# A change to a kernel

A Trainium2 kernel in raw Bass. Each change is traced through the code before it is run; then its result is given, and at the end why.

## The inputs

From the reference program:

~~~python
D_MODEL = 1024
BATCH = 1
SEQ = 256
DEPTH = 1
D_POOL = D_MODEL // 2
POOL_WINDOWS = (2, 4, 8, 16)
N_POOL_GROUPS = len(POOL_WINDOWS)
POOL_GROUP_DIM = D_POOL // N_POOL_GROUPS
V_HEAD_DIM = 64
N_HEADS = (D_MODEL // 2) // V_HEAD_DIM
D_ATTN = N_HEADS * V_HEAD_DIM
D_MIX = D_POOL + D_ATTN
QK_NOPE_DIM = 64
QK_ROPE_DIM = 32
QK_DIM = QK_NOPE_DIM + QK_ROPE_DIM
Q_LORA_RANK = D_MODEL // 4
KV_LORA_RANK = D_MODEL // 8
ROPE_THETA = 10000.0
Q_BLOCK = 128
D_IN_PROJ = D_POOL + Q_LORA_RANK + KV_LORA_RANK + QK_ROPE_DIM
N_EXPERTS = 32
TOP_K = 4
D_EXPERT = D_MODEL
SWIGLU_ALPHA = 1.702
SWIGLU_LIMIT = 7.0
MOE_BLOCK = 128
RMS_EPS = 1e-6
HEAD_DIM = 64
N_HEADS_2 = D_MODEL // HEAD_DIM
ML_HEADS = N_HEADS_2 // 4
FOX_HEADS = (N_HEADS_2 - ML_HEADS) // 2
MOBA_HEADS = N_HEADS_2 - ML_HEADS - FOX_HEADS
FOX_W = FOX_HEADS * HEAD_DIM
ML_W = ML_HEADS * HEAD_DIM
MOBA_W = MOBA_HEADS * HEAD_DIM
ML_CHUNK = 64
ML_CONV = 4
MOBA_BLOCK = 256
MOBA_TOPK = 3
ALIBI_MAX = 8.0
def setup_inputs(seed=0):
    out = dict(first_inputs(seed))
    for name, value in second_inputs(seed + 1).items():
        if name != "x":
            out[name + "_2"] = value
    return out
def setup_inputs(seed=0):
    import zlib
    import numpy as np
    out = dict(_drawn_inputs(seed))
    spreads = {}
    factors = {'b_gate_up': 8.0,
     'b_down': 8.0,
     'b_ada_2': 5.238,
     'norm1_g_2': 8.0,
     'norm2_g_2': 8.0,
     'fox_f_bias_2': 8.0,
     'fox_q_g_2': 8.0,
     'fox_k_g_2': 8.0,
     'ml_conv_b_2': 64.0,
     'ml_i_bias_2': 64.0,
     'ml_f_bias_2': 8.0,
     'ml_h_g_2': 53.041,
     'moba_q_g_2': 8.0,
     'moba_k_g_2': 8.0}
    for name, (base, spread) in spreads.items():
        noise = np.random.default_rng([zlib.crc32(name.encode()), seed]).standard_normal(out[name].shape)
        drawn = base * np.exp(spread * noise) if base else spread * noise
        out[name] = __import__('jax').numpy.asarray(drawn.astype(out[name].dtype))
    for name, factor in factors.items():
        out[name] = (out[name] * factor).astype(out[name].dtype)
    return out
~~~

## The kernel

This version passes the check below. Parts that the changes do not touch are left out, as marked.

~~~python
from contextlib import ExitStack
import concourse.bass as bass
from concourse import mybir
F32 = mybir.dt.float32
BF16 = mybir.dt.bfloat16
I32 = mybir.dt.int32
ALU = mybir.AluOpType
ACT = mybir.ActivationFunctionType
AX = mybir.AxisListType
P = 128
D = 1024
T = 256
NT = T // P
KD = D // P
# ... lines 15 to 40 left out
D_FF = 2816
FT = D_FF // P
SLOTS, SLOT = 12, 2048
CW = SLOT // KD
def split(n, w):
    return [(a, min(w, n - a)) for a in range(0, n, w)]
IN1_CHUNKS = sorted(split(IN1, CW), key=lambda c: (c[0] < D_POOL, c[0]))
IN2_W = -(-IN2 // (-(-IN2 // CW) * 16)) * 16
# ... lines 49 to 52 left out
IN2_CHUNKS = [split(IN2, IN2_W)[i] for i in IN2_ORDER]
# ... lines 54 to 58 left out
ADA_CHUNKS = [(g, k) for g in range(3) for k in range(KD)]
PAIRS = D_FF // CW
# ... lines 61 to 68 left out
N_GU2 = N_OUT2 + 4
N_DN2 = N_GU2 + 2 * PAIRS
N_END = N_DN2 + FT // 2
# ... lines 72 to 78 left out
VEC_ROWS = {}
_at = 0
for _name, _n in (("c_2", 8), ("g_attn_norm", 8), ("g_q_a", 2), ("g_kv_a", 1), ("pool_scale", 4), ("b_pool", 4),
                  ("g_out_pool", 4), ("norm1_g_2", 8), ("norm2_g_2", 8), ("g_ffn_norm", 8), ("g_out_attn", 4), ("ml_conv_w_2", 16), ("ml_conv_b_2", 4), ("ml_h_g_2", 2),
                  ("fox_q_g_2", 1), ("fox_k_g_2", 1), ("moba_q_g_2", 1), ("moba_k_g_2", 1)):
    VEC_ROWS[_name] = (_at, _n)
    _at += _n
NVEC = _at
VEC_FIRST = list(VEC_ROWS)[:7]
NVEC_FIRST = VEC_ROWS["norm1_g_2"][0]
CONST = {}
VEC_DMAS = len(VEC_ROWS) - len(VEC_FIRST) + 4
_at = 0
for _name, _n in (("ident", P), ("ones", P), ("tri_inc", P), ("tri_exc", P), ("mask", P), ("iota", PASSES * P),
                  ("slope", NT * MOBA), ("bias_row", 16), ("inv", HALF), ("pass_expert", 96), ("pass_block", 96), ("pass_floor", 96),
                  ("pass_rank", 16), ("pick", EXPERTS + 1)):
    CONST[_name] = (_at, _n)
    _at += _n
NCONST = _at
CONST_FIRST = 2 * P
STAT_W = (2, 4, 4, 2, 2, 2, 48, 8, 2)
STAT_AT = [sum(STAT_W[:i]) for i in range(len(STAT_W))]
NSTAT = sum(STAT_W)
S_ATTN, S_LAT, S_MIX, S_FFN, S_FINAL, S_NORM1, S_HEADS, S_ML, S_NORM2 = range(9)
SIGNALS = """x0_in x1_in const_in const2_in band_in vec_in vec_a_in vec2_in pos_in wpool_in bias14_in gfin_in bada_in bgu_in bdown_in router_in
brouter_in vec_turned vec_cols vec2_turned vec2_cols c_ready rows_ready rows_turned cols_dve cols_act proj_kept
lat_rows lat_turned lat_cols qkv_kept trig_arg trig_ready q_roped k_roped qk_turned q_cols k_cols
diff_done diff_kept mixed_done pooled_kept pool_sq pool_sum pool_cols ada_kept mod_turned mod_cols
out_half x_added scores_done rowmax_ready probs_ready smat_ready probs_turned pt_kept pv_done o_free att_rows att_turned att_cols
pool_steps up_steps o_up_steps o_steps parts_done parts_kept logits_done shifted exp_ready routed ranks_done
lists_ready bias_split
picked sel_ready selb_ready seld_ready gathered xg_ready clipped sig_ready act_ready act_turned actt_ready yb_ready
sel_turned selt_ready scattered
o_loaded o_picked o_gathered o_xg o_gu o_clipped o_sig o_act o_act_turned o_actt o_down o_yb o_sel_turned
# ... lines 113 to 119 stand in the diff
    def step(self, ins):
        self.n += 1
        ins.then_inc(self.own, 1)
        self.eng.wait_ge(self.own, self.n)
    def tell(self, ins, name):
        self.told[name] = self.told.get(name, 0) + 1
        ins.then_inc(self.signals[name], 1)
        self.eng.wait_ge(self.signals[name], self.told[name])
def two_blocks(nc, ins, consts, band, out):
    with ExitStack() as ctx:
        def sb(name, shape, dt=F32):
            return ctx.enter_context(nc.sbuf_tensor(name, shape, dt))
        def sem(name):
            return ctx.enter_context(nc.semaphore(name))
        ring = sb("ring", [P, SLOTS, SLOT])
        x_sb = sb("x_sb", [P, NT, D])
        rows = sb("rows", [P, NT, D])
        cols = sb("cols", [P, KD, T])
        work = sb("work", [P, 7488])
        qk = sb("qk", [P, 16, T])
        probs = sb("probs", [P, 2, 384])
        probs_flat = probs[:, :, :].rearrange("p a b -> p (a b)")
        pt = sb("pt", [P, 2, 384])
        mod = sb("mod", [P, 3, 512])
        gfin = sb("gfin", [P, D])
        gate_b = sb("gate_b", [P, D])
        bdown_b = sb("bdown_b", [96, D], BF16)
        cst = sb("cst", [P, NCONST])
        vec = sb("vec", [NVEC, P])
        vcol = sb("vcol", [P, NVEC])
        modc = sb("modc", [P, 48])
        modg = sb("modg", [P, 16])
        c_rep = sb("c_rep", [P, KD, 32])
        wide = sb("wide", [P, 1036])
        router = sb("router", [P, KD, EXPERTS])
# ... lines 155 to 172 left out
        PS = ctx.enter_context(nc.psum_tensor("PS", [P, 8, 512], F32))
        sig = {name: sem(name) for name in SIGNALS}
        landed = [sem(f"slot{i}_landed") for i in range(SLOTS)]
        chunk_used = sem("chunk_used")
# ... lines 177 to 184 left out
        ident, ones = const("ident"), const("ones")
# ... lines 186 to 190 left out
        k_rows = rows[:, :, 0:HEADS * QK].rearrange("p t (h n) -> p t h n", h=HEADS)
        lat_rows = pt[:, :, 0:384]
        lat = cols[:, 0:3, :]
# ... lines 194 to 201 left out
        att = rows[:, :, 0:512]
        sel_g = work[:, 0:128].rearrange("p (t s) -> p t s", t=NT)
        sel_s = work[:, 128:384].rearrange("p (t s) -> p t s", t=NT)
        sel_t = work[:, 384:640]
        xg = work[:, 640:1152].rearrange("p (k s) -> p k s", k=KD)
        g_min, act_buf, sg, act_t, yb = (work[:, a:a + 512] for a in range(1152, 1152 + 5 * 512, 512))
        u_clip = work[:, 3712:4224]
        sel_b = work[0:96, 4224:4256].bitcast(BF16)
        sel_d = work[0:96, 4256:4288].bitcast(BF16)
        lg = work[:, 6304:6376].rearrange("p (t e) -> p t e", t=NT)
        lr = work[:, 6376:6448].rearrange("p (t e) -> p t e", t=NT)
        top = work[:, 6448:6464].rearrange("p (t e) -> p t e", t=NT)
        logit_parts = work[:, 7000:7000 + T]
        chosen = work[:, 6464:6528].rearrange("p (t e) -> p t e", t=NT)
        gexp = work[:, 6528:6592].rearrange("p (t e) -> p t e", t=NT)
        small = work[:, 6592:6720]
        lr_row, list_f = work[0:1, 7296:7392], work[0:1, 7392:7440]
        list_eq, list_w = (qk[0:1, a:a + 6, :].rearrange("p a b -> p (a b)").rearrange("p (j i) -> p j i", j=16)
                           for a in (0, 6))
        bias_b = wide[0:96, 0:1024].bitcast(BF16)
        bdown_f = gate_b[0:96, :]
        z_rows = [cols[:, 4 * t:4 * t + 4, :].rearrange("p a b -> p (a b)") for t in range(NT)]
        proj = work[:, 0:NT * IN2].rearrange("p (t n) -> p t n", t=NT)
        tail = work[:, NT * IN2:7488]
        bias_r = tail[:, 0:T // 2].bitcast(BF16)
        bias_p = tail[:, 128:224].rearrange("p (t h) -> p t h", t=NT)
        bias_bf = tail[:, 224:240].bitcast(BF16).rearrange("p (t h) -> p t h", t=NT)
        bias_c = tail[:, 256:288].rearrange("p (t h) -> p t h", t=NT)
        logf, fg, cum = (tail[:, a:a + 20].rearrange("p (t h) -> p t h", t=NT) for a in (288, 308, 328))
        ml_e = tail[:, 348:732]
        guard, den = (tail[:, a:a + 8].rearrange("p (h t) -> p h t", t=NT) for a in (732, 740))
        rinv = tail[:, 748:764].rearrange("p (h t) -> p h t", t=NT)
        sq_buf = [rows[:, b, 0:768] for b in range(2)]
# ... lines 235 to 241 stand in the diff
            return PS[:, b, :]
        def by_rows(w, r0, n_cols, tiles):
            return w[r0:r0 + tiles * P, :].rearrange("(k p) n -> p k n", p=P)
        def chunk_source(n):
            if n in ADA_OF:
                g, k = ADA_OF[n]
                return ins["w_ada_2"][0][k * P:(k + 1) * P, g * SLOT:(g + 1) * SLOT].rearrange(
                    "(k p) n -> p k n", p=P), 1, SLOT
            if n < N_QB:
                a, w = IN1_CHUNKS[n - N_IN1]
                return ins["w_in"][0][:, a:a + w].rearrange("(k p) n -> p k n", p=P), KD, w
            if n == N_QB:
                return ins["w_q_b"][0].rearrange("(k p) n -> p k n", p=P), 2, HEADS * QK
            if n == N_KVB:
                return ins["w_kv_b"][0].rearrange("(k p) n -> p k n", p=P), 1, 1024
            if n < N_MOE:
                return by_rows(ins["w_out"][0], (n - N_OUT1) * 2 * P, D, 2), 2, D
            n_ = n
            if n_ < N_OUT2:
                a, w = IN2_CHUNKS[n_ - N_IN2]
                return ins["w_in_2"][0][:, a:a + w].rearrange("(k p) n -> p k n", p=P), KD, w
            if n_ < N_GU2:
                return by_rows(ins["w_out_2"][0], (n_ - N_OUT2) * 2 * P, D, 2), 2, D
            if n_ < N_DN2:
                j, up = divmod(n_ - N_GU2, 2)
                a = up * D_FF + j * CW
                return ins["w_gate_up_2"][0][:, a:a + CW].rearrange("(k p) n -> p k n", p=P), KD, CW
            return by_rows(ins["w_down_2"][0], (n_ - N_DN2) * 2 * P, D, 2), 2, D
        def chunk(n):
            _, k, w = chunk_source(n)
            return slot(n)[:, 0:k * w].rearrange("p (k n) -> p k n", k=k)
        gu_dram = ins["w_gate_up"][0].rearrange("e (k p) n -> (e k) p n", p=P)
        dn_dram = ins["w_down"][0].rearrange("e (s k p) n -> (e s) p k n", p=P, k=2)
# ... lines 275 to 302 left out
        def _(sp):
            def load(n):
                src, k, w = chunk_source(n)
                if n >= SLOTS:
                    sp.wait_ge(chunk_used, n - SLOTS + 1)
# ... lines 308 to 362 left out
            with sp.Fori(0, EXPERTS) as e:
                for c in range(SLOTS):
                    s = (N_MOE + c) % SLOTS
                    sp.wait_ge(chunk_used, e * SLOTS + (N_MOE + c - SLOTS + 1))
                    if c < KD:
                        sp.dma_start(ring[:, s, :], gu_dram[bass.ds(e * KD + c, 1), :, :]
                                     .rearrange("o p n -> (o p) n")).then_inc(landed[s], 16)
                    else:
                        sp.dma_start(ring[:, s, :].rearrange("p (o k n) -> p o k n", o=1, k=2),
                                     dn_dram[bass.ds(e * 4 + (c - KD), 1), :, :, :]
# ... lines 373 to 375 left out
            with sp.If(n_over > 0):
                sp.wait_ge(chunk_used, N_IN2)
                with sp.Fori(0, OVER) as j:
                    with sp.If(j < n_over):
                        e = sp.value_load(lists[0:1, bass.ds(j, 1)], min_val=0, max_val=EXPERTS - 1)
                        for c in range(SLOTS):
                            if c < KD:
                                sp.dma_start(ring[:, c, :], gu_dram[bass.ds(e * KD + c, 1), :, :]
                                             .rearrange("o p n -> (o p) n")).then_inc(sig["o_loaded"], 16)
                            else:
                                sp.dma_start(ring[:, c, :].rearrange("p (o k n) -> p o k n", o=1, k=2),
                                             dn_dram[bass.ds(e * 4 + (c - KD), 1), :, :, :]
# ... lines 388 to 390 left out
            for n in range(N_IN2, N_END):
                load(n)
            sp.wait_ge(sig["out_stored"], 16 * 4)
        @block.tensor
        def _(pe):
            def need(n):
                pe.wait_ge(landed[n % SLOTS], 16 * (n // SLOTS + 1))
            turned = [0]
            def turn_rows(wait_rows, by_tile=True):
                for t in range(NT):
                    pe.wait_ge(sig["rows_ready"], wait_rows - (NT - 1 - t if by_tile else 0))
                    for k in range(KD):
                        mm = pe.transpose(bank(k // 2)[:, (k % 2) * T + t * P:][:, 0:P],
                                          rows[:, t, k * P:(k + 1) * P], ident)
# ... lines 405 to 413 left out
            pe.transpose(bank(6)[:, 0:NVEC_FIRST], vec[0:NVEC_FIRST, :],
                         ident[0:NVEC_FIRST, 0:NVEC_FIRST]).then_inc(sig["vec_turned"], 1)
            def ada(i):
# ... lines 417 to 422 left out
                need(n)
                for j in range(4):
                    mm = pe.matmul(bank(7)[32 * j:32 * j + 32, :], c_rep[:, k, :], slot(n)[:, j * 512:(j + 1) * 512],
                                   start=(k == 0), stop=(k == KD - 1))
                mm.then_inc(chunk_used, 1)
            for i in range(ADA_FIRST):
                ada(i)
            def project(chunks, base_n, banks, first, between=None):
                for c, (a, w) in enumerate(chunks):
# ... lines 432 to 435 left out
                    need(n)
                    for t in range(NT):
                        for k in range(KD):
                            mm = pe.matmul(bank(b)[:, t * w:(t + 1) * w], cols[:, k, t * P:(t + 1) * P],
                                           chunk(n)[:, k, :], start=(k == 0), stop=(k == KD - 1))
                    mm.then_inc(chunk_used, 1)
# ... lines 442 to 447 left out
            for i in range(3):
                for t in range(NT):
                    mm = pe.transpose(bank(i // 2)[:, (i % 2) * T + t * P:][:, 0:P],
                                      lat_rows[:, t, i * P:(i + 1) * P], ident)
# ... lines 452 to 456 left out
            need(N_QB)
            for b, t, at, a, w in ((4, 0, 0, 0, 512), (5, 1, 0, 0, 512), (6, 0, 0, 512, 256), (6, 1, 256, 512, 256)):
                for k in range(2):
                    mm = pe.matmul(bank(b)[:, at:at + w], lat[:, k, t * P:(t + 1) * P],
                                   chunk(N_QB)[:, k, a:a + w], start=(k == 0), stop=(k == 1))
            mm.then_inc(chunk_used, 1)
            need(N_KVB)
            for t in range(NT):
                if t:
                    pe.wait_ge(sig["qkv_kept"], 2)
                for a in (0, 512):
                    mm = pe.matmul(bank(4 * t + a // 512), lat[:, 2, t * P:(t + 1) * P],
                                   chunk(N_KVB)[:, 0, a:a + 512], start=True, stop=True)
            mm.then_inc(chunk_used, 1)
# ... lines 471 to 477 left out
            def turn_heads(which, src, b):
                for h in (2 * b, 2 * b + 1):
                    for t in range(NT):
                        mm = pe.transpose(bank((0, 1, 4, 5)[b])[0:QK, (h % 2) * T + t * P:][:, 0:P],
                                          src[:, t, h, :], ident)
# ... lines 483 to 498 left out
            pe.transpose(bank(6)[:, 0:NVEC], vec[:, :], ident[0:NVEC, 0:NVEC]).then_inc(sig["vec2_turned"], 1)
# ... lines 500 to 527 left out
            def attention(block_no, extra=None, started=0):
                heads = list(attention_heads(block_no))
                n_heads = len(heads)
                for i in range(n_heads + 2):
# ... lines 532 to 535 left out
                    if 0 < i <= n_heads:
# ... lines 537 to 542 left out
                        for b in range(3):
                            mm = pe.transpose(bank(2 + g % 2)[:, b * P:(b + 1) * P],
                                              probs[:, g % 2, b * P:(b + 1) * P], ident)
# ... lines 546 to 561 left out
            def out_columns(base_n, c, k, t, halves=(0, 1)):
                for h in halves:
                    mm = pe.matmul(bank(2 * t + h), cols[:, k, t * P:(t + 1) * P],
                                   chunk(base_n + c)[:, k % 2, h * 512:(h + 1) * 512],
                                   start=(k == 0), stop=(k == KD - 1))
                return mm
            def project_out_start(base_n, chunks=(0, 1)):
                for c in chunks:
                    need(base_n + c)
# ... lines 571 to 573 left out
                    mm.then_inc(chunk_used, 1)
            def project_out_end(base_n):
                need(base_n + 2)
                need(base_n + 3)
                for t, halves in PARTS:
                    for k in range(4, KD):
                        mm = out_columns(base_n, k // 2, k, t, halves)
                        if (t, halves) == PARTS[-1] and k % 2:
                            mm.then_inc(chunk_used, 1)
                        elif k == KD - 1:
# ... lines 584 to 587 left out
            for f in range(4):
                for t in range(NT):
                    mm = pe.transpose(bank(4 + f // 2)[:, (f % 2) * T + t * P:][:, 0:P], att[:, t, f * P:(f + 1) * P],
                                      ident)
# ... lines 592 to 595 left out
            def turn_mod(g, b):
                pe.wait_ge(sig["ada_kept"], g + 1)
                for q in range(4):
                    mm = pe.transpose(bank(b)[:, q * P:(q + 1) * P], mod[:, g, q * P:(q + 1) * P], ident)
# ... lines 600 to 610 left out
            for k in (0, 4):
                for j in range(4):
                    mm = pe.matmul(bank(4)[32 * j:32 * j + 32, 0:T], router[:, k + j, :], cols[:, k + j, :],
# ... lines 614 to 634 left out
            def moe_gather(done):
                for k in range(KD):
                    for t in range(NT):
                        mm = pe.matmul(bank(2)[:, k * CAP:(k + 1) * CAP], rows[:, t, k * P:(k + 1) * P],
                                       sel_g[:, t, :], start=(t == 0), stop=(t == NT - 1))
                mm.then_inc(done, 1)
            def moe_gate_up(weights, used):
# ... lines 642 to 645 left out
                for k in range(KD):
                    w = weights(k)
                    for b in range(2):
                        for h in range(2):
                            mm = pe.matmul(bank(b)[CAP * h:CAP * (h + 1), :], xg[:, k, :],
                                           w[:, b * FE + h * 512:b * FE + (h + 1) * 512],
                                           start=False, stop=(k == KD - 1))
                    used(mm, k)
            def moe_turn_sel(done):
                for t in range(NT):
                    mm = pe.transpose(bank(3)[:, t * P:(t + 1) * P], sel_s[:, t, :], ident)
                mm.then_inc(done, 1)
            def moe_turn_act(done):
                for j in range(4):
                    mm = pe.transpose(bank(0)[:, j * P:(j + 1) * P], act_buf[:, j * P:(j + 1) * P], ident)
# ... lines 661 to 686 left out
            with pe.Fori(0, EXPERTS) as e:
# ... lines 688 to 695 left out
                moe_gate_up(ring_w(0), lambda mm, k: mm.then_inc(chunk_used, 1))
# ... lines 697 to 707 left out
                moe_down(ring_w(KD), lambda mm, s: mm.then_inc(chunk_used, 1))
# ... lines 709 to 712 left out
            with pe.If(n_over > 0):
                with pe.Fori(0, OVER) as j:
                    with pe.If(j < n_over):
# ... lines 716 to 720 left out
                        moe_gate_up(lambda k: ring[:, k, :],
                                    lambda mm, k: mm.then_inc(sig["o_gu"], 1) if k == KD - 1 else None)
# ... lines 723 to 726 left out
                        moe_down(lambda s: ring[:, KD + s, :],
# ... lines 728 to 734 left out
            def turn_soft(i):
# ... lines 736 to 738 left out
                for f in (2 * i, 2 * i + 1):
                    c = (C_FQ + f * P) if f < 6 else (C_BQ + (f - 6) * P)
                    for t in range(NT):
                        mm = pe.transpose(bank(i % 2)[:, (f % 2) * T + t * P:][:, 0:P], proj[:, t, c:c + P], ident)
# ... lines 743 to 749 left out
            def turn_bias():
                pe.wait_ge(sig["cum_kept"], 1)
                for t in range(NT):
                    mm = pe.transpose(bank(7)[0:48, t * P:(t + 1) * P], bias_p[:, t, :], ident)
                mm.then_inc(sig["cumt_turned"], 1)
            def turn_conv():
                pe.wait_ge(sig["proj_kept"], len(IN1_CHUNKS) + R_CONV)
                for f in range(4):
                    for t in range(NT):
                        mm = pe.transpose(bank(2 + f // 2)[:, (f % 2) * T + t * P:][:, 0:P],
                                          proj[:, t, C_MQ + f * P:C_MQ + (f + 1) * P], ident)
                mm.then_inc(sig["conv_turned"], 1)
            between = {}
            for i in range(3):
                between.setdefault(R_FOX + 2 + i, []).append(lambda i=i: turn_soft(i))
                between.setdefault(R_MOBA + 2 + i, []).append(lambda i=i: turn_soft(3 + i))
            between.setdefault(R_GATES + 1, []).append(sum_decay)
            between.setdefault(R_GATES + 2, []).append(turn_bias)
            between.setdefault(R_CONV + 1, []).append(turn_conv)
            def first_scores():
                pe.wait_ge(sig["heads_cols"], 6)
                for head in list(attention_heads(2))[:2]:
                    scores(head)
            between[R_CONV + 1].append(first_scores)
            project(IN2_CHUNKS, N_IN2, (4, 5), len(IN1_CHUNKS), between)
            pe.wait_ge(sig["proj_kept"], len(IN1_CHUNKS) + len(IN2_CHUNKS))
            attention(2, started=2)
            def spread(g, j0, first, halves=(0, 1)):
                if first:
                    pe.wait_ge(sig["bcast_kept"], first)
                for i in halves:
                    j = j0 + i
                    mm = pe.matmul(bank(6 + i), ident[:, 32 * j:32 * j + 1].to_broadcast([P, P]), mod[:, g, :],
                                   start=True, stop=True)
                if halves[-1] == 1:
                    mm.then_inc(sig["bcast_done"], 1)
            spread(1, 0, 0, (0,))
            pe.wait_ge(sig["o_free"], 4)
            turn_rows(7, by_tile=False)
            spread(1, 0, 0, (1,))
            need_cols()
            project_out_start(N_OUT2)
            project_out_end(N_OUT2)
            spread(2, 2, 1)
# ... lines 794 to 833 stand in the diff
                mm.then_inc(chunk_used, 1)
            need(N_END - 2)
            need(N_END - 1)
            for t, halves in PARTS:
                for f in range(FT - 4, FT):
                    mm = down_columns(f, t, halves)
                    if (t, halves) == PARTS[-1] and f % 2:
                        mm.then_inc(chunk_used, 1)
                    elif f == FT - 1:
                        mm.then_inc(sig["out_half"], 1)
        @block.scalar
        def _(act):
            do = Steps(act, act_own, sig)
            for name in VEC_FIRST[2:]:
                at, n = VEC_ROWS[name]
                src = ins[name][0] if name == "b_pool" else ins[name].rearrange("o (k p) -> (o k) p", p=P)
                act.dma_start(vec[at:at + n, :], src).then_inc(sig["vec_a_in"], 16)
            turned = [0]
            def keep_cols(scale, shift=None):
                turned[0] += 1
                for k in range(4, KD):
                    act.wait_ge(sig["rows_turned"], 4 * (turned[0] - 1) + k // 2 + 1)
                    ins_ = nc.scalar.activation(cols[:, k, :], bank(k // 2)[:, (k % 2) * T:(k % 2 + 1) * T],
                                                ACT.Identity, scale=scale(k) if scale else 1.0,
                                                bias=shift(k) if shift else 0.0)
                    do.tell(ins_, "cols_act")
            act.wait_ge(sig["vec_cols"], 1)
            a = VEC_ROWS["c_2"][0]
            do.tell(nc.scalar.activation(c_rep[:, :, :], vcol[:, a:a + KD].unsqueeze(2).to_broadcast([P, KD, 32]),
                                         ACT.Silu), "c_ready")
            keep_cols(lambda k: col("g_attn_norm", k))
            def keep_proj(dst, chunks, banks, base_n, between=None):
                for c, (a, w) in enumerate(chunks):
                    act.wait_ge(chunk_used, base_n + c + 1)
                    do.tell(nc.scalar.copy(dst[:, :, a:a + w],
                                           bank(banks[c % 2])[:, 0:NT * w].rearrange("p (t n) -> p t n", t=NT)),
                            "proj_kept")
                    for other in (between or {}).get(c + 1, ()):
                        other()
            act.wait_ge(sig["trig_arg"], 1)
# ... lines 874 to 877 left out
            act.wait_ge(chunk_used, N_QB + 1)
            for t in range(NT):
                do.tell(nc.scalar.copy(flat_q[:, t, 0:512], bank(4 + t)), "qkv_kept")
            do.tell(nc.scalar.copy(flat_q[:, :, 512:768], bank(6).rearrange("p (t n) -> p t n", t=NT)), "qkv_kept")
            act.wait_ge(chunk_used, N_KVB + 1)
            for t in range(NT):
                for a in (0, 512):
                    do.tell(nc.scalar.copy(flat_kv[:, t, a:a + 512], bank(4 * t + a // 512)), "qkv_kept")
            act.wait_ge(sig["diff_done"], 1)
            for b in range(2):
                do.tell(nc.scalar.copy(diff[:, 2 * b:2 * b + 2, :],
                                       bank(2 + b).rearrange("p (g t) -> p g t", g=2)), "diff_kept")
            act.wait_ge(sig["bias_split"], 1)
            for b in range(4):
                act.wait_ge(sig["qk_turned"], b + 1)
                do.tell(nc.scalar.copy(qk[0:QK, 2 * b:2 * b + 2, :],
# ... lines 894 to 916 left out
            def attention(block_no, extra=None, started=0):
                heads = list(attention_heads(block_no))
                n_heads = len(heads)
                for i in range(n_heads + 1):
                    if started <= i < n_heads:
                        exps(i, heads[i])
                    if i:
# ... lines 924 to 927 left out
                        do.tell(nc.scalar.copy(pt[:, g % 2, :], bank(2 + g % 2)[:, 0:384]), "pt_kept")
# ... lines 929 to 932 left out
            for f in range(4):
                do.tell(nc.scalar.activation(cols[:, 4 + f, :], bank(4 + f // 2)[:, (f % 2) * T:(f % 2 + 1) * T],
# ... lines 935 to 943 left out
            def keep_sel(done):
                return nc.scalar.copy(sel_t, bank(3)[:, 0:T]).then_inc(done, 1)
            def sigmoid(done):
                return nc.scalar.activation(sg, g_min, ACT.Sigmoid, scale=ALPHA).then_inc(done, 1)
            def keep_act(done):
                return nc.scalar.copy(act_t, bank(0)).then_inc(done, 1)
            def keep_y(done):
                return nc.scalar.copy(yb, bank(3)).then_inc(done, 1)
            nc.scalar.activation(sel_t, const("iota")[:, 0:T], ACT.Copy, scale=0.0)
            nc.scalar.activation(yb, const("iota"), ACT.Copy, scale=0.0).then_inc(sig["yb_ready"], 1)
            with act.Fori(0, EXPERTS) as e:
# ... lines 955 to 961 left out
                act.wait_ge(chunk_used, e * SLOTS + (N_MOE + SLOTS))
# ... lines 963 to 977 left out
            for i in range(2 * NT):
                t = i % NT
                act.wait_ge(sig["x_summed" if i < NT else "z_ready"], t + 1)
                do.tell(nc.scalar.activation(rows[:, t, :], x_sb[:, t, :] if i < NT else z_rows[t], ACT.Square,
# ... lines 982 to 1006 left out
                        do.tell(ins_, "heads_cols")
                    else:
                        do.step(ins_)
            def keep_conv():
                act.wait_ge(sig["conv_turned"], 1)
                for b in range(2):
                    do.tell(nc.scalar.copy(conv_x[:, 2 * b:2 * b + 2, 3:3 + T],
                                           bank(2 + b).rearrange("p (c t) -> p c t", c=2)), "conv_in")
            between = {R_FOX: [lambda: squares(0)], R_MOBA: [lambda: squares(1)]}
            for i in range(3):
                between.setdefault(R_FOX + 2 + i, []).append(lambda i=i: keep_soft(i))
                between.setdefault(R_MOBA + 2 + i, []).append(lambda i=i: keep_soft(3 + i))
            between.setdefault(R_GATES, []).append(log_sigmoid)
            between.setdefault(R_CONV + 1, []).append(keep_conv)
            for i, head in enumerate(list(attention_heads(2))[:2]):
                between[R_CONV + 1].append(lambda i=i, head=head: exps(i, head))
            keep_proj(proj, IN2_CHUNKS, (4, 5), N_IN2, between)
            def conv_tanhs(*channels):
                for c in channels:
                    act.wait_ge(sig["conv_sum"], c + 1)
                    do.tell(nc.scalar.activation(conv_x[:, c, 0:T], qk[:, 12 + c, :], ACT.Tanh, scale=0.5),
                            "conv_tanh")
            def ml_finish():
                act.wait_ge(sig["ml_m"], 1)
                do.tell(nc.scalar.activation(guard, guard, ACT.Exp, scale=-1.0), "ml_guard")
                do.tell(nc.scalar.activation(proj[:, :, C_MO:C_MO + 256], proj[:, :, C_MO:C_MO + 256], ACT.Tanh,
                                             scale=0.5), "ml_tanh")
            attention(2, {2: [lambda: conv_tanhs(0, 1)], 3: [lambda: conv_tanhs(2, 3)], ML_HI + 1: [ml_finish]}, started=2)
            def keep_bcast(n):
                act.wait_ge(sig["bcast_done"], n)
                do.step(nc.scalar.copy(gate_b[:, 0:512], bank(6)))
                do.tell(nc.scalar.copy(gate_b[:, 512:1024], bank(7)), "bcast_kept")
            keep_cols(lambda k: col("ml_h_g_2", 1) if k == 4 else 1.0)
            keep_bcast(1)
# ... lines 1041 to 1057 stand in the diff
                act.dma_start(out[0, t * P:(t + 1) * P, h * 512:(h + 1) * 512],
                              x_sb[:, t, h * 512:(h + 1) * 512]).then_inc(sig["out_stored"], 16)
            act.wait_ge(sig["out_stored"], 16 * 4)
        @block.vector
        def _(dve):
            v = nc.vector
            do = Steps(dve, dve_own, sig)
            def rsqrt(dst, src, tmp):
                do.step(v.tensor_scalar(dst.bitcast(I32), src.bitcast(I32), 1, None, ALU.logical_shift_right))
                do.step(v.tensor_scalar(dst.bitcast(I32), dst.bitcast(I32), -1.0, RSQRT_GUESS, ALU.mult, ALU.add))
                for _ in range(3):
                    do.step(v.tensor_tensor(tmp, dst, src, ALU.mult))
                    do.step(v.scalar_tensor_tensor(out=tmp, in0=tmp, scalar=-0.5, in1=dst, op0=ALU.mult, op1=ALU.mult))
                    do.step(v.scalar_tensor_tensor(out=dst, in0=tmp, scalar=1.5, in1=dst, op0=ALU.add, op1=ALU.mult))
            def rstd(request, n, first=0, width=None):
                at = slice(first, first + (width or STAT_W[request]))
                src, dst = stat(ms, request)[:, at], stat(rs, request)[:, at]
                do.step(v.tensor_scalar(src, src, 1.0 / n, EPS, ALU.mult, ALU.add))
                rsqrt(dst, src, rsqrt_tmp[:, 0:at.stop - at.start])
                return dst
            def norm_rows(request, t):
                do.step(v.tensor_tensor_reduce(out=rows[:, t, :], in0=x_sb[:, t, :], in1=x_sb[:, t, :], scale=1.0,
                                               scalar=0.0, op0=ALU.mult, op1=ALU.add,
                                               accum_out=stat(ms, request)[:, t:t + 1]))
                r_ = rstd(request, D, t, 1)
                do.tell(v.tensor_scalar(rows[:, t, :], x_sb[:, t, :], r_, None, ALU.mult), "rows_ready")
            turned = [0]
            def keep_cols(scale, shift=None):
                turned[0] += 1
                for k in range(4):
                    dve.wait_ge(sig["rows_turned"], 4 * (turned[0] - 1) + k // 2 + 1)
                    src = bank(k // 2)[:, (k % 2) * T:(k % 2 + 1) * T]
                    if shift:
                        ins_ = v.tensor_scalar(cols[:, k, :], src, scale(k), shift(k), ALU.mult, ALU.add)
                    else:
                        ins_ = v.tensor_scalar(cols[:, k, :], src, scale(k), None, ALU.mult)
# ... lines 1094 to 1103 left out
            do.step(v.tensor_copy(identb[:, :], ident))
# ... lines 1105 to 1174 left out
            def keep_pooled():
                for g in range(GROUPS):
                    do.tell(v.tensor_scalar(cols[:, g, :], pooled[:, g, :], col("g_out_pool", g), None, ALU.mult),
# ... lines 1178 to 1181 left out
            def keep_ada(g):
                dve.wait_ge(sig["bada_in"], 64)
                dve.wait_ge(chunk_used, ada_at(KD * g + KD - 1) + 1)
# ... lines 1185 to 1208 left out
            def group_end(lo, hi, last):
# ... lines 1210 to 1225 left out
                for t in range(NT):
                    ins_ = v.tensor_tensor(rows[:, t, at:at + n * HD].rearrange("p (h d) -> p h d", h=n),
# ... lines 1228 to 1248 left out
            for t in range(NT):
                do.step(v.tensor_tensor_reduce(out=rows[:, t, 512:1024], in0=att[:, t, :], in1=att[:, t, :], scale=1.0,
# ... lines 1251 to 1258 left out
            def part_done(product, t, h, last_chunk):
                if (t, h) == (NT - 1, 1):
                    dve.wait_ge(chunk_used, last_chunk)
# ... lines 1262 to 1328 left out
            def keep_x(done):
                a = VEC_ROWS["g_ffn_norm"][0]
                v.tensor_tensor(xg, bank(2).rearrange("p (k s) -> p k s", k=KD),
                                vcol[:, a:a + KD].unsqueeze(2).to_broadcast([P, KD, CAP]), ALU.mult).then_inc(done, 1)
# ... lines 1333 to 1357 left out
            with dve.Fori(0, EXPERTS) as e:
                pick_scatter(e, slice(0, P), sig["sel_ready"])
                pick_gather(e + 1, slice(0, CAP), sig["picked"])
                dve.wait_ge(chunk_used, e * SLOTS + (N_MOE + KD))
# ... lines 1362 to 1408 left out
            for t in range(NT):
                do.tell(v.tensor_scalar(rows[:, t, :], z_rows[t], r2[:, t:t + 1], None, ALU.mult), "rows_ready")
# ... lines 1411 to 1469 left out
            y_ml = rows[:, :, 384:640].rearrange("p t (h d) -> p t h d", h=ML)
# ... lines 1471 to 1473 left out
                for c in channels:
                    dve.wait_ge(sig["conv_tanh"], c + 1)
                    y_ = qk[:, 12 + c, :]
                    do.tell(v.scalar_tensor_tensor(out=y_, in0=conv_x[:, c, 0:T], scalar=1.0, in1=y_, op0=ALU.add,
                                                   op1=ALU.mult), "conv_silu")
            def ml_squares():
                for t in range(NT):
                    do.step(v.tensor_tensor(ml_sq, y_ml[:, t], y_ml[:, t], ALU.mult))
                    do.step(v.tensor_reduce(ml_st[:, t, :], ml_sq, AX.X, ALU.add))
            def ml_gate():
                dve.wait_ge(sig["ml_tanh"], 1)
                do.step(v.tensor_scalar(ml_r, ml_r, 0.5, None, ALU.mult))
                for t in range(NT):
                    do.step(v.tensor_tensor(y_ml[:, t], y_ml[:, t],
                                            ml_r[:, t, :].unsqueeze(2).to_broadcast([P, ML, HD]), ALU.mult))
                do.tell(v.scalar_tensor_tensor(out=rows[:, :, 384:640], in0=proj[:, :, C_MO:C_MO + 256], scalar=1.0,
                                               in1=rows[:, :, 384:640], op0=ALU.add, op1=ALU.mult), "rows_ready")
            attention(2, {3: [lambda: conv_silus(0, 1)], 4: [lambda: conv_silus(2, 3)], ML_HI + 2: [ml_squares], ML_HI + 3: [lambda: rstd(S_ML, HD)], ML_HI + 4: [ml_gate]},
                      started=2)
            keep_cols(lambda k: col("ml_h_g_2", 0) if k == 3 else 1.0)
            def add_gated(base, t, tell, product, last_chunk):
                for h in range(2):
                    part_done(product, t, h, last_chunk)
                    g_, xs = gate_b[:, h * 512:(h + 1) * 512], x_sb[:, t, h * 512:(h + 1) * 512]
                    tmp = rows[:, t, h * 512:(h + 1) * 512]
                    do.step(v.tensor_tensor(tmp, bank(base + 2 * t + h), g_, ALU.mult))
                    do.tell(v.tensor_tensor(xs, xs, tmp, ALU.add), tell)
            dve.wait_ge(sig["bcast_kept"], 1)
            for t in range(NT):
                add_gated(0, t, "gate_used", 1, N_OUT2 + 4)
                norm_rows(S_NORM2, t)
            keep_cols(lambda k: modg[:, 8 + k:9 + k], lambda k: modc[:, 24 + k:25 + k])
            dve.wait_ge(sig["rows_turned"], 20)
# ... lines 1507 to 1518 stand in the diff
        def _(pool):
            steps = 0
            for parts, full, loaded in ((bias_b, bgu_f, "bgu_in"), (bdown_b, bdown_f, "bdown_in")):
                pool.wait_ge(sig[loaded], 48)
                for hi in (96, 64, 32):
                    done = sig["pool_steps"] if hi > 32 else sig["bias_split"]
                    nc.gpsimd.tensor_copy(parts[0:hi, :], full[0:hi, :]).then_inc(done, 1)
                    if hi > 32:
                        steps += 1
                        pool.wait_ge(sig["pool_steps"], steps)
                        nc.gpsimd.tensor_tensor(full[0:hi - 32, :], full[0:hi - 32, :], parts[0:hi - 32, :],
                                                ALU.subtract).then_inc(sig["pool_steps"], 1)
                        steps += 1
                        pool.wait_ge(sig["pool_steps"], steps)
_INS = ["x", "positions", "g_attn_norm", "w_in", "w_pool", "b_pool", "pool_scale", "g_q_a", "w_q_b", "g_kv_a", "w_kv_b",
        "g_out_pool", "g_out_attn", "w_out", "g_ffn_norm", "w_router", "b_router", "w_gate_up", "b_gate_up", "w_down",
        "b_down", "g_final", "c_2", "w_ada_2", "b_ada_2", "norm1_g_2", "norm2_g_2", "w_in_2", "fox_f_bias_2",
        "fox_q_g_2", "fox_k_g_2", "ml_conv_w_2", "ml_conv_b_2", "ml_i_bias_2", "ml_f_bias_2", "ml_h_g_2",
        "moba_q_g_2", "moba_k_g_2", "w_out_2", "w_gate_up_2", "w_down_2"]
def shape_constants():
    import numpy as np
    c = np.zeros((P, NCONST), np.float32)
    def put(name, a):
        at, n = CONST[name]
        c[:np.shape(a)[0], at:at + n] = a
    i = np.arange(P)
    put("ident", np.eye(P))
    put("ones", np.ones((P, P)))
    put("tri_inc", i[:, None] <= i[None, :])
    put("tri_exc", i[:, None] < i[None, :])
    put("mask", np.where(i[None, :] <= i[:, None], 0.0, NEG))
    put("iota", np.tile((np.arange(PASSES)[:, None] * CAP + i[None, :] % CAP).reshape(1, -1), (P, 1)))
    slopes = np.float32(2.0) ** (np.float32(-8.0) * np.arange(1, MOBA + 1, dtype=np.float32) / np.float32(MOBA))
    tok = np.arange(NT)[None, :, None] * P + i[:, None, None]
    put("bias_row", (i[0:48, None] % 16 == np.arange(16)[None, :]))
# ... lines 1554 to 1584 left out
~~~

## The check

Each version is built for the chip and then run in the instruction-level simulator with its race detector on. The run must end, and the outputs must be finite and agree with the reference within bounds. A version can fail by a data race, a semaphore race, a deadlock, NaN or inf, wrong values, a read of memory that it has not written, or a refusal by the build. The simulator fills memory that was never written with NaN and refuses most reads of bytes that still belong to an earlier tile.

## Change 1, to the kernel above

~~~diff
--- before.py
+++ after.py
@@ -113,7 +113,7 @@
 o_selt o_scattered o_ring_back
 moe_done x_summed x_squared z_ready r_ready x_scaled ff_ready ff_ln decay_ready cum_done cum_kept cumt_turned bias_rows conv_in conv_turned
 conv_sum conv_tanh conv_silu qk_sq sq_used heads_ready heads_turned heads_cols ml_exp ml_m ml_guard ml_tanh
-bcast_done bcast_kept gate_used silu_ready h_ready h_turned h_cols out_ready out_stored""".split()
+bcast_done bcast_kept gate_used silu_ready h_ready out_ready out_stored""".split()
 class Steps:
     def __init__(self, eng, own, signals):
         self.eng, self.own, self.signals, self.n, self.told = eng, own, signals, 0, {}
@@ -235,7 +235,6 @@
         conv_x = wide[:, :].rearrange("p (c t) -> p c t", c=CONV)
         h_t = work[:, 0:FT * T].rearrange("p (f t) -> p f t", f=FT)
         h_sil = work[:, FT * T:FT * T + 1024].rearrange("p (b n) -> p b n", b=2)
-        h_rows = rows[:, :, 0:512]
         def slot(n):
             return ring[:, n % SLOTS, :]
         def bank(b):
@@ -794,40 +793,30 @@
             pe.wait_ge(sig["gate_used"], 4)
             turn_rows(9)
             need_cols()
-            for j in range(PAIRS + 1):
-                if j < PAIRS:
-                    if j >= 2:
-                        pe.wait_ge(sig["h_ready"], j - 1)
-                    if j == 1:
-                        pe.wait_ge(sig["bcast_kept"], 2)
-                    for up in range(2):
-                        n = N_GU2 + 2 * j + up
-                        need(n)
-                        for t in range(NT):
-                            for k in range(KD):
-                                mm = pe.matmul(bank(4 + 2 * (j % 2) + up)[:, t * CW:(t + 1) * CW],
-                                               cols[:, k, t * P:(t + 1) * P], chunk(n)[:, k, :],
-                                               start=(k == 0), stop=(k == KD - 1))
-                        mm.then_inc(chunk_used, 1)
-                if j >= 1:
-                    i = j - 1
-                    pe.wait_ge(sig["h_ready"], i + 1)
-                    if i >= 2:
-                        pe.wait_ge(sig["h_cols"], i - 1)
+            for j in range(PAIRS):
+                if j >= 2:
+                    pe.wait_ge(sig["h_ready"], j - 1)
+                if j == 1:
+                    pe.wait_ge(sig["bcast_kept"], 2)
+                for up in range(2):
+                    n = N_GU2 + 2 * j + up
+                    need(n)
                     for f in range(2):
-                        for t in range(NT):
-                            mm = pe.transpose(bank(i % 2)[:, f * T + t * P:][:, 0:P],
-                                              h_rows[:, i % 2, t * CW + f * P:t * CW + (f + 1) * P], ident)
-                    mm.then_inc(sig["h_turned"], 1)
+                        for k in range(KD):
+                            mm = pe.matmul(bank(4 + 2 * (j % 2) + up)[:, f * T:(f + 1) * T],
+                                           chunk(n)[:, k, f * P:(f + 1) * P], cols[:, k, :],
+                                           start=(k == 0), stop=(k == KD - 1))
+                    mm.then_inc(chunk_used, 1)
             def down_columns(f, t, halves=(0, 1)):
                 for h in halves:
                     mm = pe.matmul(bank(4 + 2 * t + h), h_t[:, f, t * P:(t + 1) * P],
                                    chunk(N_DN2 + f // 2)[:, f % 2, h * 512:(h + 1) * 512],
                                    start=(f == 0), stop=(f == FT - 1))
                 return mm
-            pe.wait_ge(sig["h_cols"], PAIRS)
             for c in range(FT // 2 - 2):
                 need(N_DN2 + c)
+                if c < 2:
+                    pe.wait_ge(sig["h_ready"], PAIRS - 1 + c)
                 for f in (2 * c, 2 * c + 1):
                     for t in range(NT):
                         mm = down_columns(f, t)
@@ -1041,17 +1030,11 @@
             keep_cols(lambda k: modg[:, 8 + k:9 + k], lambda k: modc[:, 24 + k:25 + k])
             act.wait_ge(sig["gate_used"], 4)
             keep_bcast(2)
-            for j in range(PAIRS + 1):
-                if j < PAIRS:
-                    act.wait_ge(chunk_used, N_GU2 + 2 * j + 1)
-                    if j >= 2:
-                        act.wait_ge(sig["h_ready"], j - 1)
-                    do.tell(nc.scalar.activation(h_sil[:, j % 2, :], bank(4 + 2 * (j % 2)), ACT.Silu), "silu_ready")
-                if j >= 1:
-                    i = j - 1
-                    act.wait_ge(sig["h_turned"], i + 1)
-                    do.tell(nc.scalar.copy(h_t[:, 2 * i:2 * i + 2, :],
-                                           bank(i % 2).rearrange("p (f t) -> p f t", f=2)), "h_cols")
+            for j in range(PAIRS):
+                act.wait_ge(chunk_used, N_GU2 + 2 * j + 1)
+                if j >= 2:
+                    act.wait_ge(sig["h_ready"], j - 1)
+                do.tell(nc.scalar.activation(h_sil[:, j % 2, :], bank(4 + 2 * (j % 2)), ACT.Silu), "silu_ready")
             for i in range(4):
                 t, h = divmod(i, 2)
                 act.wait_ge(sig["out_ready"], i + 1)
@@ -1507,12 +1490,11 @@
             for j in range(PAIRS):
                 dve.wait_ge(sig["silu_ready"], j + 1)
                 dve.wait_ge(chunk_used, N_GU2 + 2 * j + 2)
-                if j >= 2:
-                    dve.wait_ge(sig["h_turned"], j - 1)
-                do.tell(v.tensor_tensor(h_rows[:, j % 2, :], h_sil[:, j % 2, :], bank(5 + 2 * (j % 2)), ALU.mult),
+                do.tell(v.tensor_tensor(h_t[:, 2 * j:2 * j + 2, :],
+                                        h_sil[:, j % 2, :].rearrange("p (f t) -> p f t", f=2),
+                                        bank(5 + 2 * (j % 2)).rearrange("p (f t) -> p f t", f=2), ALU.mult),
                         "h_ready")
             dve.wait_ge(sig["bcast_kept"], 2)
-            dve.wait_ge(sig["h_turned"], PAIRS)
             for t in range(NT):
                 add_gated(4, t, "out_ready", 2, N_END)
         @block.gpsimd
~~~

### Trace

Step 1. The hunks, in order.
- SIGNALS: `h_turned` and `h_cols` are removed.
- Views: `h_rows = rows[:, :, 0:512]` is removed. `h_t` is work[0:FT*T] and `h_sil` the 1024 words after it.
- PE gate/up: the transposes into banks 0 and 1 are gone. Weights become the stationary operand and `cols[:, k, :]` the moving one, output `bank(4 + 2 * (j % 2) + up)[:, f * T:(f + 1) * T]`.
- PE down: `wait_ge(sig["h_cols"], PAIRS)` becomes `h_ready >= PAIRS - 1 + c` for c of 0 and 1. The banks are 4 + 2t + h.
- ACT: only the Silu into `h_sil` stays, and the copy to `h_t` goes.
- DVE: the product goes straight to `h_t[:, 2j:2j+2, :]`. The waits on `h_turned` go, both in the loop and before `add_gated(4, ...)`.

Step 2. Numbers. CW = 2048 // 8 = 256, FT = 2816 // 128 = 22 and PAIRS = 2816 // 256 = 11. `h_t` covers work[0:5632] and `h_sil` work[5632:6656], inside 7488. Each pair has two feature tiles of 128.

Step 3. Is the swapped product right? For pair j, tile f, the stationary operand is `chunk(n)[:, k, f * P:(f + 1) * P]`, [128 inputs, 128 features], and the moving one is [128 inputs, 256 tokens]. The output is [128 features, 256 tokens] at columns 256f of one 512-column bank. The feature is j*256 + f*128 + p, which matches `h_t[:, 2j+f, t]`. The down product reads `h_t[:, f, t * P:(t + 1) * P]` as [features, tokens] against the w_down rows of the same f. The layout agrees, and each output stays within one bank.

Step 4. Do the two groups in one bank disturb each other? Group f=0 runs k=0..7 before f=1 starts. The Trainium skill's PSUM page states that the first matmul of a group clears bits and not data, over the whole bank. Group 0 is complete by then, so its values stay.

Step 5. Is the DVE operand set legal? In0 is `h_sil` in SBUF, in1 is bank 5 or 7, and the output is SBUF fp32. One tensor input comes from PSUM, and all three views are [128, 2, 256]. This is legal.

Step 6. Reuse of gate/up banks within the loop. j=0 uses banks 4 and 5. j=1 uses 6 and 7 after `bcast_kept >= 2`, which covers the ACT reads of the spread rows. j=2 returns to 4 and 5 after `h_ready >= 1`: DVE finished pair 0, and it had waited for `silu_ready >= 1`, so both readers are done. j=9 takes 6 and 7 after `h_ready >= 8` (pair 7). j=10 takes 4 and 5 after `h_ready >= 9` (pair 8). These trips are closed.

Step 7. `h_sil` reuse: ACT at j=2 waits for `h_ready >= 1`, and at j=10 for `h_ready >= 9`. Each covers the last reader of the same half.

Step 8. Is the early DVE write of `h_t` over `proj` safe? DVE first waits for `silu_ready >= 1`, and ACT's `tell` waits for each of its instructions, so its earlier work reads are over. It also waits for `chunk_used >= N_GU2 + 2`, raised by PE matmuls issued after the attention reads of `proj`. The TensorE page states that matmuls complete in program order. No overlap remains there.

Step 9. Removed waits that guarded `rows`. The only PE reader left is `turn_rows(9)`. The line `dve.wait_ge(sig["rows_turned"], 20)` stands before the pair loop, so `tmp` in `add_gated` can overwrite `rows` afterwards. With `h_rows` gone, the `h_turned` wait before it guards nothing.

Step 10. Down, data side. c=0 reads `h_t` tiles 0 and 1, written by pair 0, and `h_ready >= 10` covers them. c=1 waits for 11, so every later tile is covered too. No unwritten `h_t` is read.

Step 11. Down, bank side: are the banks free at c=0? PE has just issued pair 10, whose banks are 4 + 2*(10 % 2) + up = 4 and 5. It then waits for the landed slot of N_DN2, a DMA semaphore, and for `h_ready >= PAIRS - 1 + 0 = 10`. The tenth increment belongs to j=9, the reader of bank 7. The next instruction is `down_columns(0, 0)`, with t=0 and h=0,1: it writes `bank(4 + 2 * t + h)`, banks 4 and 5, with `start=True`.

Step 12. Who still reads banks 4 and 5? ACT at j=10 waits for `chunk_used >= N_GU2 + 21` and runs Silu on `bank(4)`. DVE at j=10 waits for `silu_ready >= 11` and `chunk_used >= N_GU2 + 22`, then reads `bank(5)`. Its completion is the eleventh `h_ready`. PE asks for that increment only at c=1, after c=0 has already written banks 4, 5, 6 and 7 for f=0 and f=1.

Step 13. Could another line order them? The removed `wait_ge(sig["h_cols"], PAIRS)` did: the eleventh `h_cols` followed the eleventh `h_ready`. `need(N_DN2)` concerns only a DMA that may have been prefetched, and the ring lets it start once `chunk_used` reaches N_DN2 - 11, well before pair 10 ends. DVE's read of bank 5 even follows pair 10's last up matmul and that Silu, so PE can reach bank 5 first. Nothing printed closes this.

Step 14. Consequences. A PE write meets an ACT read of bank 4 and a DVE read of bank 5, unordered, on all quadrants. The PSUM page names such same-bank access as a collision. Values of pair 10 may also be lost, but the missing order holds on every schedule.

Step 15. Remaining places. Banks 6 and 7 at c=0 are free by `h_ready >= 10`. The final stage `add_gated(4, ...)` waits on `out_half` or `chunk_used` through `part_done`, unchanged. For deadlock: each `h_ready` needs only ACT and PE progress from its own or earlier pairs, and PE's thresholds of 10 and 11 are reachable with 11 tells. No cycle appears. No printed line still uses the removed names.

Step 16. Weighing. The layout, the operands and the buffer reuse hold. The fault is the c=0 threshold: it protects the pair of odd parity, while PAIRS = 11 makes the last pair even and leaves it in banks 4 and 5. Wrong values could follow from it, but the race detector should meet the unordered write first. The forecast is a data race on PSUM banks 4 and 5 between the first down matmuls and the last pair's Silu and multiply.

Verdict before the run: it fails with a data race (chance of passing: 4 in 100).

### Result

The version failed with a data race.

~~~text
PsumBankConflict: PSUM bank conflict (core 0): PE WRITE(PS) and the earlier Activation READ(PS) both use PSUM bank 4, partitions 0-31, and nothing orders them: the earlier instruction is Activation instruction #315 and engine PE is only synchronized with Activation instructions through #314.
Prior Instruction I-3055 : ACT Activation wait:S[h_ready]>=9 out=[dt.float32@work_set+5632:[[7488, 128], [1, 512]]] in=[dt.float32@PS_set+2048:[[4096, 128], [1, 512]], 0, 1, 0] func=ActivationFunctionType.Silu  update:S[silu_ready]++1
Current Instruction I-2347 :  PE Matmult wait:S[h_ready]>=10 out=[dt.float32@PS_set+2048:[[4096, 128], [1, 512]]] in=[dt.float32@ring_set+4096:[[24576, 128], [1, 512]], dt.float32@work_set:[[7488, 128], [1, 128]]] start_tensor_calc=True stop_tensor_calc=False tile_size=(128, 128) tile_position=(0, 0) 
~~~

## Trying a fix

Steps 11 to 13 found this. Activation #315 is the Silu of j=10, waiting for `h_ready` >= 9; the Matmult on bank 4 waits only for 10. A repair can count the eleventh `h_ready` before the first down matmul, which also frees bank 5.

~~~diff
--- before.py
+++ after.py
@@ -816,6 +816,6 @@
             for c in range(FT // 2 - 2):
                 need(N_DN2 + c)
-                if c < 2:
-                    pe.wait_ge(sig["h_ready"], PAIRS - 1 + c)
+                if c == 0:
+                    pe.wait_ge(sig["h_ready"], PAIRS)
                 for f in (2 * c, 2 * c + 1):
                     for t in range(NT):
~~~

The eleventh `h_ready` follows the multiply of pair 10, which itself followed the Silu through `silu_ready` >= 11, so both readers precede the first down write. The vector loop needs nothing from the down product, hence no cycle, and 11 is the last count. What remains is a fault hidden behind the first, in the final `add_gated` or the swapped layout; steps 3 and 9 argue against both. Chance of passing: 93 in 100.

The patched version passed the check.

The run confirms that the wait for the eleventh `h_ready` orders the first down matmuls after the last pair's Silu and multiply; the patched version was not run on a chip. The patch cures the fault and keeps the direct product into `h_t`. Banks 6 and 7 needed only the wait for 10, but the first writes of c=0 go to banks 4 and 5, so the wait for 11 has to stand before them.

## Why change 1 failed

A matmul phase that takes over a PSUM bank must be ordered after that bank's last reader in the quadrants it writes, not only after its own input. The rule comes from the Trainium skill's PSUM page: two engines on one bank and quadrant at once collide, without arbitration. Before the change, PE waited for the eleventh `h_ready` at `pe.wait_ge(sig["h_ready"], i + 1)` with i = 10, and `pe.wait_ge(sig["h_cols"], PAIRS)` followed; either wait ordered the first down write after both readers. A run on the chip could come out wrong through a collision or through lost pair 10 values (not run).

The trace in hindsight. The forecast was right, and by the true cause. Steps 11 and 12 decided it. Step 15 rests partly on left-out lines, since the body of `part_done` is only partly printed. The result settles bank 4; the bank 5 pair of step 12 stays unreported but follows from the same wait. The lost values of step 14 were not observed, and in the patched version the wait for `PAIRS` closes that path.

To carry over. When a change removes a stage between two matmul phases that share rotating PSUM banks, work out from the trip count and the rotation which banks the last trips leave in use, and check that the next phase's first write to each bank is ordered after that bank's last reader, not only after its own input data.
